# A change to a kernel

A Trainium2 kernel in raw Bass. Each change is traced through the code before it is run; then its result is given, and at the end why.

## The inputs

From the reference program:

~~~python
D_MODEL = 1024
BATCH = 1
SEQ = 512
DEPTH = 1
DEC_BATCH = 8
DEC_SEQ = 1
PAST_LEN = 4096
PAGE_SIZE = 128
MIX_WIDTH = D_MODEL
LRU_WIDTH = MIX_WIDTH // 2
LRU_HEADS = 8
LRU_HEAD_DIM = LRU_WIDTH // LRU_HEADS
CONV_WIDTH = 4
LRU_C = 8.0
MLA_WIDTH = MIX_WIDTH - LRU_WIDTH
MLA_HEADS = 8
QK_NOPE_DIM = 64
QK_ROPE_DIM = 32
QK_HEAD_DIM = QK_NOPE_DIM + QK_ROPE_DIM
V_HEAD_DIM = MLA_WIDTH // MLA_HEADS
Q_LORA_RANK = 256
KV_LORA_RANK = 128
ROPE_THETA = 10000.0
ATTN_SCALE = QK_HEAD_DIM ** -0.5
D_FF = 2816
FFN_CONV_WIDTH = 3
Q_BLOCK = 128
EPS = 1e-6
IN_COLS = 2 * LRU_WIDTH + Q_LORA_RANK + KV_LORA_RANK + QK_ROPE_DIM
IN_SPLITS = (LRU_WIDTH, 2 * LRU_WIDTH, 2 * LRU_WIDTH + Q_LORA_RANK,
             2 * LRU_WIDTH + Q_LORA_RANK + KV_LORA_RANK)
kernel_name = 'hymba_rglru_mla_convffn_adaln_step'
~~~

The reference program's inputs, by name, type and shape:

~~~text
x_prompt: float32 [1, 512, 1024]
x_sample: float32 [8, 1, 1024]
cache_kv_latent: float32 [1, 320, 128, 128]
cache_k_rope: float32 [1, 320, 128, 32]
state_lru_h: float32 [1, 8, 512]
state_lru_conv: float32 [1, 8, 3, 512]
state_ffn_conv: float32 [1, 8, 2, 5632]
page_table: int32 [8, 32]
c_prompt: float32 [1, 1024]
c_sample: float32 [8, 1024]
w_ada: float32 [1, 1024, 6144]
b_ada: float32 [1, 6144]
norm1_g: float32 [1, 1024]
w_in: float32 [1, 1024, 1440]
lru_conv_w: float32 [1, 4, 512]
lru_conv_b: float32 [1, 512]
lru_w_a: float32 [1, 8, 64, 64]
lru_b_a: float32 [1, 512]
lru_w_x: float32 [1, 8, 64, 64]
lru_b_x: float32 [1, 512]
lru_lambda: float32 [1, 512]
q_lora_norm_g: float32 [1, 256]
w_uq: float32 [1, 256, 768]
q_nope_norm_g: float32 [1, 64]
q_rope_norm_g: float32 [1, 32]
kv_lora_norm_g: float32 [1, 128]
k_rope_norm_g: float32 [1, 32]
w_ukv: float32 [1, 128, 1024]
k_nope_norm_g: float32 [1, 64]
lru_out_norm_g: float32 [1, 512]
mla_out_norm_g: float32 [1, 512]
w_o: float32 [1, 1024, 1024]
norm2_g: float32 [1, 1024]
w_up: float32 [1, 1024, 5632]
ffn_conv_w: float32 [1, 3, 5632]
ffn_conv_b: float32 [1, 5632]
w_down: float32 [1, 2816, 1024]
~~~

## The kernel

This version passes the check below. Parts that the changes do not touch are left out, as marked.

~~~python
import math
from contextlib import ExitStack
import concourse.bass as bass
from concourse import mybir
F32 = mybir.dt.float32
FR = mybir.dt.float32r
I32 = mybir.dt.int32
ALU = mybir.AluOpType
ACT = mybir.ActivationFunctionType
AX = mybir.AxisListType
RMAX = bass.bass_isa.ReduceOp.max
P = 128
D = 1024
KT = D // P
NP, NS = 512, 8
T = NP + NS
H = T // 2
LT = 4
LW = LT * P
HEADS = 8
NOPE, ROPE, VD = 64, 32, 64
QK = NOPE + ROPE
KV = 128
# ... lines 24 to 49 left out
NCONST = _c
# ... lines 51 to 78 left out
class Steps:
    def __init__(self, eng, sem):
        self.eng, self.sem, self.n, self.base = eng, sem, 0, 0
    def did(self, ins):
        ins.then_inc(self.sem, 1)
        self.n += 1
        return self.base + self.n
    def need(self, v):
        self.eng.wait_ge(self.sem, v)
    def seq(self, ins):
        self.need(self.did(ins))
    def enter(self, i, per):
        self.start, self.base, self.n, self.per = self.n, self.n + i * per, 0, per
    def leave(self, laps):
        assert self.n == self.per, (self.n, self.per)
# ... lines 94 to 125 stand in the diff
    def __init__(self, first, order):
        self.count = len(order)
        self.q, self.qms, self.qrot, self.kn, self.kms, self.vw, self.qa, self.pv = ({} for _ in range(8))
# ... lines 129 to 150 left out
GT = [4] * (NG - 1) + [1]
# ... lines 152 to 186 left out
def build(nc, t):
    with ExitStack() as ctx:
        def sb(name, shape, dt=F32):
            return ctx.enter_context(nc.sbuf_tensor(name, shape, dt))
# ... lines 191 to 195 left out
        cst = sb("cst", [P, NCONST])
# ... lines 197 to 199 left out
        xT = sb("xT", [P, KT, T])
        h_at = -(-nc.sbuf_base // 32) * 32
        hT = sb("hT", [P, KT, T])
        sq = sb("sq", [P, KT, T])
# ... lines 204 to 210 stand in the diff
        row_of = sb("row_of", [P, NS], I32)
        half_of = sb("half_of", [P, 2, NS], I32)
        UT = sb("UT", [P, 2 * FT, 10])
        FS = sb("FS", [P, 2 * FT, 2 * NS])
        rw_at = -(-nc.sbuf_base // 32) * 32
# ... lines 216 to 222 stand in the diff
        ident, ones = C("ident"), C("ones")
        def pr(name, k=0, n=1, rows=(0, P)):
            return par[rows[0]:rows[1], ROWS[name] + k:ROWS[name] + k + n]
        x_tok = RB[:, 0:4 * D].rearrange("p (a d) -> p a d", a=4)
# ... lines 227 to 239 left out
        XC = take(LT * T).rearrange("p (t n) -> p t n", t=LT)
# ... lines 241 to 249 left out
        qlT = sb("qlT", [P, 2, T])
        kvT = sb("kvT", [P, T])
        krT = sb("krT", [P, T])
# ... lines 253 to 266 left out
        QRS = sb("QRS", [P, NS, HEADS])
        OLR = sb("OLR", [HEADS, NS, KV])
        QBD = sb("QBD", [P, NS, 4, HEADS])
# ... lines 270 to 276 stand in the diff
        snd = [take(KTILES * HEADS) for _ in range(2)]
        srd = [take(KTILES * HEADS) for _ in range(2)]
        mx = [take(HEADS) for _ in range(2)]
# ... lines 280 to 282 left out
        turned = take(3 * 5 * P).rearrange("p (g n) -> p g n", g=3)
# ... lines 284 to 301 left out
        hH, hL = parts_at("normed", [P, KT, T], h_at)
        actH, actL = parts_at("hidden", [P, FT, T], rb_at)
        h2 = RB[:, 2 * FF:2 * FF + KT * T].rearrange("p (k n) -> p k n", k=KT)
        h1 = RB[:, 2092 + 2 * LT * T:2092 + 4 * LT * T].rearrange("p (k n) -> p k n", k=KT)
        h1L = nc.alloc_sbuf_tensor_at("input_low", [P, KT, T], FR, offset=rw_at + 4 * 4096)
        wiH, wiL = parts_at("input_weights", [P, 2, KT, P], behind_at)
# ... lines 308 to 324 left out
        psum_full = [sem(f"psum_full{i}") for i in range(4)]
        psum_free = [sem(f"psum_free{i}") for i in range(4)]
        def halves(j, rows=(0, P)):
            return ps[j % 4][rows[0]:rows[1], :, 0:H]
        def flat(j):
            return ps[j % 4][:, :, :].rearrange("p a b -> p (a b)")
        def two(ap):
            return ap.rearrange("p (a n) -> p a n", a=2)
        s_ident = sem("identity_in")
        s_cst = sem("other_consts_in")
# ... lines 335 to 337 left out
        s_nsum = sem("squares_added")
        s_ada = [sem(f"w_ada_in{i}") for i in range(4)]
        s_ada2 = [sem(f"w_ada_second_in{i}") for i in range(4)]
        s_hp = sem("h_scaled")
# ... lines 342 to 344 left out
        s_win = [sem(f"w_in_in{i}") for i in range(3)]
# ... lines 346 to 352 left out
        s_rs = sem("rstd_done")
# ... lines 354 to 362 left out
        s_sp = sem("softplus_done")
# ... lines 364 to 367 left out
        s_mix = sem("mixed_done")
# ... lines 369 to 378 left out
        s_wt = sem("key_projection_turned")
        s_nm = sem("row_max_done")
        s_pn = sem("probs_normed")
        s_pt = sem("page_table_in")
        s_row = sem("cache_rows_known")
        s_ada_used = sem("w_ada_chunks_used")
# ... lines 385 to 419 left out
        s_wihi = sem("input_weights_high")
        s_wilo = sem("input_weights_low")
# ... lines 422 to 429 left out
        def full(eng, j, lap=0):
            eng.wait_ge(psum_full[j % 4], j // 4 + 1 + lap)
        def claim(eng, j, lap=0):
            if j // 4 >= 1 or not isinstance(lap, int):
# ... lines 434 to 484 stand in the diff
            def head_weights(e, h):
                sp.dma_start(wuq[:, e, :, :], wq[:, :, h, :]).then_inc(s_hw[e], 16)
                sp.dma_start(wukv[:, e, :], wk[:, h, :]).then_inc(s_hw[e], 16)
# ... lines 488 to 493 left out
            for a in range(5):
                sp.wait_ge(psum_free[(J_LOUT + a) % 4], free_value(J_LOUT + a))
            sp.dma_start(t["o_kv_p"].rearrange("l b (a p) d -> p (l b a) d", p=P), otok[:, 0:4, 0:KV]).then_inc(s_out, 16)
            sp.dma_start(t["o_kr_p"].rearrange("l b (a p) d -> p (l b a) d", p=P), otok[:, 0:4, KV:KV + ROPE]).then_inc(s_out, 16)
            sp.dma_start(t["o_kv_s"].rearrange("l b s d -> (l b s) d"), otok[0:NS, 4, 0:KV]).then_inc(s_out, 16)
            sp.dma_start(t["o_kr_s"].rearrange("l b s d -> (l b s) d"), otok[0:NS, 4, KV:KV + ROPE]).then_inc(s_out, 16)
            for a in range(5, 7):
                sp.wait_ge(psum_free[(J_LOUT + a) % 4], free_value(J_LOUT + a))
            sp.dma_start(t["o_lru_h_p"].rearrange("l b w -> (l b) w"), lout[0:1, 0, :]).then_inc(s_out, 16)
# ... lines 503 to 508 stand in the diff
                head_weights(e, bass.ds(2 + e, 1))
            with sp.Fori(0, HEAD_LAPS - 1) as i:
# ... lines 511 to 534 left out
            def last_rows(r):
                for j in J_FT[2 * r:2 * r + 2]:
                    sp.wait_ge(psum_free[j % 4], free_value(j))
# ... lines 538 to 550 left out
            for n in range(5):
                sp.wait_ge(psum_free[(J_Y + n) % 4], free_value(J_Y + n))
# ... lines 553 to 559 left out
        def _(pool):
            nc.gpsimd.memset(par_rows[:, :, :], 0.0).then_inc(s_parz, 1)
            nc.gpsimd.memset(BD[:, :, :, :], 0.0).then_inc(s_bdz, 1)
            def add_squares(first, n, squares, added):
                for k in range(1, n):
                    pool.wait_ge(s_sq, squares + k + 1)
# ... lines 566 to 591 stand in the diff
                nc.gpsimd.indirect_dma_start(dst.rearrange("p c d -> p (c d)"), None, src, bass.IndirectOffsetOnAxis(ap=rows, axis=0)).then_inc(done, 16)
            def cached_keys(e, s):
                fetch(kr_[e][:, 0:PAGES, :], ck, row_of[:, s:s + 1], s_krc[e])
            def cached_latents(e, s):
# ... lines 596 to 601 stand in the diff
                cached_latents(n, n)
            for e in range(2):
# ... lines 604 to 607 left out
            def new_key(e, s):
                nc.gpsimd.tensor_copy(kr_[e][0:1, PAGES, :], newrow[0:1, s, KV:KV + ROPE]).then_inc(s_newc, 1)
            def new_latent(e, s):
                nc.gpsimd.tensor_copy(lat[e][0:1, PAGES, :], newrow[0:1, s, 0:KV]).then_inc(s_newc, 1)
# ... lines 612 to 617 left out
            def low_latents(v, g):
# ... lines 619 to 623 left out
                pool.wait_ge(psum_free[j % 4], free_value(j))
                c = 4 * P - GT[g] * P
                nc.gpsimd.tensor_tensor(latL[:, g % 3, c:4 * P], turned[:, g % 3, c:4 * P], latH[:, g % 3, c:4 * P].bitcast(F32), ALU.subtract).then_inc(s_lo, 1)
            for g in range(2):
                low_latents(1, g)
            for v in range(1, NS + 1):
                for g in range(NG):
# ... lines 631 to 639 left out
                    elif v < NS:
                        low_latents(v + 1, g + 2 - NG)
                    if 1 < v < NS and g == PV_AT:
                        full(pool, J_UNIT1 + UNIT * (v - 2) + UJ["pv", 0])
# ... lines 644 to 650 stand in the diff
            with pool.Fori(0, FT // 2) as i:
                for e in range(2):
                    for g in range(2):
                        pool.wait_ge(psum_free[(J_UP + 2 * e + g) % 4], free_value(J_UP + 2 * e + g, i))
                        nc.gpsimd.tensor_copy(UT[:, bass.ds(FT * g + 2 * i + e, 1), :], UU[e][:, g, NP:UW]).then_inc(s_ut, 1)
        @block.tensor
        def _(pe):
            mm = nc.tensor.matmul
            def tr(out, in_, n):
                return nc.tensor.transpose(out, in_, ident[0:n, 0:n])
            def both(j, lhsT, src, start, stop, rows=(0, P), lap=0):
                for h in range(2):
                    last = mm(ps[j % 4][rows[0]:rows[1], h, 0:H], lhsT, src[:, h * H:(h + 1) * H], start=start, stop=stop)
                return last
            pe.wait_ge(s_ident, 16)
            pe.wait_ge(s_x, 32)
            for k in range(KT):
                j = J_XT + k
                claim(pe, j)
                for a in range(4):
                    tr(flat(j)[:, P * a:P * a + P], x_tok[:, a, P * k:P * k + P], P)
                tr(flat(j)[:, NP:T], xs_tok[:, P * k:P * k + P], NS).then_inc(psum_full[j % 4], 1)
            claim(pe, J_C)
            pe.wait_ge(s_silu, 2)
# ... lines 675 to 697 stand in the diff
                for k in range(n):
                    pe.wait_ge(s_sq, base + k + 1)
                    last = both(j, ones, sq[:, first + k, :], k == 0, k == n - 1)
                last.then_inc(psum_full[j % 4], 1)
            def added_sum(j, tile, nth):
# ... lines 703 to 710 stand in the diff
            claim(pe, J_FPAR)
            tr(flat(J_FPAR)[:, 0:88], par_rows[0:88, 1, :], 88)
            tr(flat(J_FPAR)[:, 88:176], par_rows[0:88, 2, :], 88).then_inc(psum_full[J_FPAR % 4], 1)
            claim(pe, J_STATE)
            for k in range(LT):
                tr(flat(J_STATE)[:, 24 * k:24 * k + 24], st_tok[:, P * k:P * k + P], 24)
# ... lines 717 to 724 stand in the diff
            def three(j, wH, wL, m, srcH, srcL, k, first, final):
                for n, (w, src) in enumerate(((wH, srcH), (wH, srcL), (wL, srcH))):
                    last = both(j, w[:, m, :], src[:, k, :], first and n == 0, final and n == 2)
                return last
# ... lines 729 to 751 stand in the diff
                    j = J_GATE + g * LT + k
# ... lines 753 to 779 stand in the diff
                j = J_LOUT + a
                n = P if a < 4 else NS
                claim(pe, j)
                tr(flat(j)[0:n, 0:KV], kvT[:, P * a:P * a + n], P)
# ... lines 784 to 786 left out
            for n, (src, c0, w) in enumerate(((TA, NP - 1, 9), (XX, NP, 11))):
                j = J_LOUT + 5 + n
                claim(pe, j)
# ... lines 790 to 798 stand in the diff
                for k in range(2):
                    last = both(J.q[e], wuq[:, e, k, :], qlT[:, k, :], k == 0, k == 1, (0, QK))
                last.then_inc(psum_full[J.q[e] % 4], 1)
                claim(pe, J.kn[e], lap)
                mm(flat(J.kn[e])[0:NOPE, 0:NP], wukv[:, e, 0:NOPE], kvT[:, 0:NP], start=True, stop=True)
                tr(flat(J.kn[e])[0:NOPE, 512:512 + P], wukv[:, e, 0:NOPE], P).then_inc(psum_full[J.kn[e] % 4], 1)
            def mean_squares(J, e, pair, lap):
                claim(pe, J.qms[e], lap)
                pe.wait_ge(s_qsq, 2 * pair + e + 1)
                both(J.qms[e], C("blk", QK, (0, QK)), sq[0:QK, 2 * e, :], True, True, (0, QK)).then_inc(psum_full[J.qms[e] % 4], 1)
# ... lines 809 to 812 left out
            def rotate(J, e, pair, lap):
                claim(pe, J.qrot[e], lap)
                pe.wait_ge(s_qn, 2 * pair + e + 1)
                both(J.qrot[e], C("perm", QK, (0, QK))[:, NOPE:QK], hb[e]["q"][0:QK, :], True, True, R).then_inc(psum_full[J.qrot[e] % 4], 1)
# ... lines 817 to 821 left out
            def through_keys(J, e, pair, lap):
# ... lines 823 to 825 left out
                mm(flat(J.qa[e])[:, 0:NS], hb[e]["wt"][0:NOPE, :], hb[e]["gq"][0:NOPE, :], start=True, stop=True).then_inc(psum_full[J.qa[e] % 4], 1)
# ... lines 827 to 912 left out
            def unit(base, lap, e, s, v):
                pe.wait_ge(s_kwq, 2 * v)
                for g in range(NG):
# ... lines 916 to 922 left out
                    for n in range(GT[g]):
# ... lines 924 to 927 left out
                        at = P * (4 - GT[g] + n)
# ... lines 929 to 947 left out
            pe.wait_ge(psum_free[J_PVLAST % 4], free_value(J_PVLAST))
# ... lines 949 to 967 left out
            pe.wait_ge(psum_free[J_OL % 4], free_value(J_OL))
# ... lines 969 to 972 left out
            norm_sum(J_NMLA, LT, KT + 8)
            out_projection(1, range(LT))
            out_projection(0, range(LT, KT))
            out_projection(1, range(LT, KT))
# ... lines 977 to 983 stand in the diff
            j = J_FST
            claim(pe, j)
# ... lines 986 to 1029 left out
        def _(act):
# ... lines 1031 to 1033 left out
            def rstd(j, width, rows=(0, P), lap=0, dst=None):
                full(act, j, lap)
                dst = rs[rows[0]:rows[1], :] if dst is None else dst
                A(two(dst), halves(j, rows), ACT.Ln, bias=epsc[rows[0]:rows[1], :], scale=1.0 / width).then_inc(psum_free[j % 4], 1)
                act.wait_ge(psum_free[j % 4], free_value(j, lap))
# ... lines 1039 to 1047 left out
            A(c_th, c_tok, ACT.Tanh, scale=0.5).then_inc(s_silu, 1)
            load_rows("lru_conv_w", t["lru_conv_w"].rearrange("l w (r p) -> (l w r) p", p=P))
            for name, a, b in (("gq", "q_nope_norm_g", "q_rope_norm_g"), ("gk", "k_nope_norm_g", "k_rope_norm_g")):
                r = ROWS[name]
                act.dma_start(par_rows[r:r + 1, 0, 0:NOPE], t[a]).then_inc(s_par, 16)
                act.dma_start(par_rows[r:r + 1, 0, NOPE:QK], t[b]).then_inc(s_par, 16)
# ... lines 1054 to 1060 left out
            for r in range(4):
                act.dma_start(page_of[r:P:4, :], t["page_table"].rearrange("b n -> n b"), allow_slow_non_contiguous=True).then_inc(s_pt, 16)
            for k in range(KT):
# ... lines 1064 to 1077 stand in the diff
            for k in range(KT):
                act.wait_ge(s_hp, k + 1)
# ... lines 1080 to 1094 stand in the diff
                    j = J_GATE + g * LT + k
                    full(act, j)
                    A(two(dst[:, k, :]), halves(j), ACT.Tanh, bias=small[:, 20 + 4 * g + k:21 + 4 * g + k],
# ... lines 1098 to 1103 stand in the diff
            for k in range(LT):
                A(TA[:, k, :], TA[:, k, :], ACT.Tanh, bias=small[:, 28 + k:29 + k], scale=small[:, 28 + k:29 + k]).then_inc(s_ta, 1)
            def gate_branch(k):
                j = J_WIN[LT + k]
# ... lines 1108 to 1119 left out
            A(TA[:, :, :], TA[:, :, :], ACT.Exp, scale=0.5).then_inc(s_lru, 1)
            rstd(J_NQ, QL, dst=sq[:, 0, :]).then_inc(s_rs, 1)
            rstd(J_NKV, KV, dst=sq[:, 1, :]).then_inc(s_rs, 1)
            rstd(J_KR[0], 1, (NOPE, QK), dst=sq[NOPE:QK, 2, :]).then_inc(s_rs, 1)
            gate_branch(2)
            gate_branch(3)
            for k in range(LT):
                act.wait_ge(psum_free[J_WIN[LT + k] % 4], free_value(J_WIN[LT + k]))
# ... lines 1128 to 1130 left out
            for k in range(LT):
                A(sq[:, 4 + k, :], XC[:, k, :], ACT.Square).then_inc(s_sq, 1)
            rstd(J_NLRU, LW).then_inc(s_rs, 1)
            def copy_out(j, dst, src, lap=0):
                full(act, j, lap)
                A(dst, src, ACT.Copy).then_inc(psum_free[j % 4], 1)
                act.wait_ge(psum_free[j % 4], free_value(j, lap))
            def projected(J, e, lap):
                q, k = hb[e]["q"][0:QK, :], hb[e]["k"][0:NOPE, :]
                copy_out(J.q[e], two(q), halves(J.q[e], (0, QK)), lap)
                A(sq[0:QK, 2 * e, :], q, ACT.Square).then_inc(s_qsq, 1)
# ... lines 1142 to 1144 left out
                act.wait_ge(psum_free[J.kn[e] % 4], free_value(J.kn[e], lap))
                A(sq[0:NOPE, 4 + 2 * e, 0:NP], k, ACT.Square).then_inc(s_ksq, 1)
            def head_rstd(J, e, lap):
                rstd(J.qms[e], 1, (0, QK), lap, sq[0:QK, 2 * e + 1, :]).then_inc(s_qrs, 1)
# ... lines 1149 to 1151 left out
                act.wait_ge(psum_free[J.kms[e] % 4], free_value(J.kms[e], lap))
                A(r, r, ACT.Exp, scale=-0.5).then_inc(s_krs, 1)
            def head_probs(J, e, pair):
                for n in range(4):
                    j = J.s[e][n]
# ... lines 1157 to 1162 stand in the diff
                j = J.pv[e]
                full(act, j, lap)
                A(hT[VD * e:VD * e + VD, bass.ds(LT + pair, 1), 0:NP].rearrange("p o n -> p (o n)"),
# ... lines 1166 to 1192 left out
            def rstd_keys(e, v):
                act.wait_ge(s_sqr, KTILES * v)
                A(ssd[e], ssd[e], ACT.Ln, bias=epsc, scale=1.0 / NOPE).then_inc(s_act2, 1)
                act.wait_ge(s_act2, v)
                A(ssd[e], ssd[e], ACT.Exp, scale=-0.5).then_inc(s_drs, 1)
# ... lines 1198 to 1307 left out
            for m in range(1, KT):
                down_high(m)
                if m >= 3 and m % 2 == 1:
                    if m > 3:
                        act.wait_ge(s_kept, 16 * (m - 3))
                    for n in (m - 3, m - 2):
                        j, w = J_FT[n], ft_width(n)
                        full(act, j)
                        A(ft_tok[:, D * (n % 2):D * (n % 2) + w], flat(j)[0:10, 0:w], ACT.Copy).then_inc(psum_free[j % 4], 1)
# ... lines 1317 to 1321 left out
        def _(dve):
            V = nc.vector
            st = Steps(dve, s_dve)
            MUL, ADD, SUB = ALU.mult, ALU.add, ALU.subtract
            def copy_out(j, dst, src, ready=None):
                full(dve, j)
                V.tensor_copy(dst, src).then_inc(psum_free[j % 4], 1)
# ... lines 1329 to 1342 stand in the diff
                V.tensor_copy(xT[:, k, :], flat(j)[:, 0:T]).then_inc(psum_free[j % 4], 1)
                if k == 3:
# ... lines 1345 to 1363 stand in the diff
            dve.wait_ge(s_sp, 2)
            u, z, acc, z2 = small[:, 8:12], small[:, 12:16], small[:, 16:20], small[:, 40:44]
            st.seq(V.tensor_scalar(acc, u, 2.0, None, ADD))
            st.seq(V.reciprocal(acc, acc))
# ... lines 1368 to 1374 left out
            st.seq(V.tensor_scalar(small[:, 36:40], small[:, 36:40], 0.0, None, ALU.max))
            st.seq(V.tensor_tensor(acc, acc, small[:, 36:40], ADD))
            st.did(V.tensor_scalar(small[:, 28:32], acc, 4.0, None, MUL))
            st.did(V.tensor_scalar(small[:, 32:36], acc, -4.0, None, MUL))
# ... lines 1379 to 1387 stand in the diff
            for n in range(2):
                dve.wait_ge(psum_free[J_COL[n] % 4], free_value(J_COL[n]))
            st.seq(V.tensor_scalar(gmod[:, :, :], modT[:, KT:2 * KT, :], 1.0, None, ADD))
            V.tensor_tensor(gmod[:, :, :], gmod[:, :, :], pr("norm1_g", 0, KT).unsqueeze(2).to_broadcast([P, KT, 9]), MUL).then_inc(s_gain, 1)
# ... lines 1392 to 1396 left out
            def split_normed(whole, low, base):
                for k in range(KT):
                    dve.wait_ge(s_h, base + k + 1)
                    V.tensor_copy(hH[:, k, :], whole[:, k, :]).then_inc(s_hhi, 1)
                    dve.wait_ge(s_hhi, base + k + 1)
                    V.tensor_tensor(low[:, k, :], whole[:, k, :], hH[:, k, :].bitcast(F32), SUB).then_inc(s_hlo, 1)
            split_normed(h1, h1L, 0)
            full(dve, J_WIN[0])
            v = st.did(V.memset(XX[:, :, 0:3], 0.0))
            for k in range(LT):
# ... lines 1407 to 1412 stand in the diff
                    w = pr("lru_conv_w", 4 * tap + k)
                    x = XX[:, k, tap:tap + NP]
                    if tap == 0:
                        dve.wait_ge(psum_free[J_WIN[k] % 4], free_value(J_WIN[k]))
# ... lines 1417 to 1421 left out
            for tap in range(4):
                w = pr("lru_conv_w", 4 * tap, 4).unsqueeze(2).to_broadcast([P, LT, NS])
                x = st4[:, :, :, tap] if tap < 3 else XX[:, :, 3 + NP:3 + T]
                st.seq(V.tensor_tensor(tmp, x, w, MUL))
                other = pr("lru_conv_b", 0, 4).unsqueeze(2).to_broadcast([P, LT, NS]) if tap == 0 else dec
                ins = V.tensor_tensor(dec, tmp, other, ADD)
                if tap < 3:
# ... lines 1429 to 1434 stand in the diff
            dve.wait_ge(s_xc, 4)
# ... lines 1436 to 1441 stand in the diff
            st.seq(V.memset(TA[:, :, 0:1], 1.0))
            st.seq(V.scalar_tensor_tensor(TI[:, :, :], TI[:, :, :], 0.5, TA[:, :, :], MUL, MUL))
            for k in range(LT):
                v = st.did(V.tensor_tensor_scan(TA[:, k, 0:NP], AA[:, k, 0:NP], TI[:, k, 0:NP], 0.0, MUL, ADD))
            v = st.did(V.tensor_tensor(TA[:, :, NP:T], AA[:, :, NP:T], h04, MUL))
            st.need(v)
            V.tensor_tensor(TA[:, :, NP:T], TA[:, :, NP:T], TI[:, :, NP:T], ADD).then_inc(s_lrud, 1)
            dve.wait_ge(s_lrud, 1)
            dve.wait_ge(s_rs, 2)
            for k in range(2):
                V.scalar_tensor_tensor(qlT[:, k, :], qlT[:, k, :], pr("q_lora_norm_g", k), sq[:, 0, :], MUL, MUL).then_inc(s_ql, 1)
            dve.wait_ge(s_rs, 3)
            V.scalar_tensor_tensor(kvT[:, :], kvT[:, :], pr("kv_lora_norm_g"), sq[:, 1, :], MUL, MUL).then_inc(s_kvn, 1)
            dve.wait_ge(s_rs, 4)
# ... lines 1456 to 1461 stand in the diff
            V.tensor_tensor(two(qrot[NOPE:QK, :]), halves(j, R), two(C("sin", T, R)), MUL).then_inc(psum_free[j % 4], 1)
# ... lines 1463 to 1478 stand in the diff
                full(dve, j)
                V.tensor_copy(otok[0:n, a, :], flat(j)[0:n, 0:KV + ROPE]).then_inc(psum_free[j % 4], 1)
            for n, w in enumerate((9, 11)):
# ... lines 1482 to 1490 stand in the diff
            def normed(e, pair):
                q, k = hb[e]["q"][0:QK, :], hb[e]["k"][0:NOPE, :]
                nth = 2 * pair + e + 1
                dve.wait_ge(s_qrs, nth)
                V.scalar_tensor_tensor(q, q, pr("gq", 0, 1, (0, QK)), sq[0:QK, 2 * e + 1, :], MUL, MUL).then_inc(s_qn, 1)
                dve.wait_ge(s_krs, nth)
                V.scalar_tensor_tensor(k, k, pr("gk", 0, 1, N0), sq[0:NOPE, 5 + 2 * e, 0:NP], MUL, MUL).then_inc(s_kn, 1)
                dve.wait_ge(s_qn, nth)
                V.tensor_scalar(hb[e]["gq"][0:NOPE, :], hb[e]["q"][0:NOPE, NP:T], pr("gk", 0, 1, N0), None, MUL).then_inc(s_gq, 1)
            def rotated(J, e, pair, lap):
# ... lines 1501 to 1503 left out
                V.tensor_tensor(two(qrot[NOPE:QK, :]), halves(j, R), two(C("sin", T, R)), MUL).then_inc(psum_free[j % 4], 1)
                st.seq(V.tensor_tensor(qr, qr, C("cos", T, R), MUL))
                dve.wait_ge(psum_free[j % 4], free_value(j, lap))
                st.seq(V.tensor_tensor(qr, qr, qrot[NOPE:QK, :], ADD))
                V.tensor_copy(QRS[NOPE:QK, :, bass.ds(2 * pair + e, 1)], hb[e]["q"][NOPE:QK, NP:T].unsqueeze(2)).then_inc(s_qr, 1)
            def through_keys(J, e, pair, lap):
                j = J.qa[e]
                full(dve, j, lap)
                V.tensor_copy(QA[:, :, bass.ds(2 * pair + e, 1)], flat(j)[:, 0:NS].unsqueeze(2)).then_inc(psum_free[j % 4], 1)
            def row_max(J, e, pair, lap):
                b = hb[e]
                for n in range(4):
# ... lines 1516 to 1518 left out
                    V.tensor_tensor(d, d, C("mask"), ADD).then_inc(s_msk, 1)
# ... lines 1520 to 1569 left out
            for n in range(4):
                rows = slice(ROPE * n, ROPE * n + ROPE)
                ins = V.tensor_copy(QBD[rows, :, n, :], src[rows, :, :])
# ... lines 1573 to 1789 left out
~~~

## The check

Each version is built for the chip and then run in the instruction-level simulator with its race detector on. The run must end, and the outputs must be finite and agree with the reference within bounds. A version can fail by a data race, a semaphore race, a deadlock, NaN or inf, wrong values, a read of memory that it has not written, or a refusal by the build. The simulator fills memory that was never written with NaN and refuses most reads of bytes that still belong to an earlier tile.

## Change 1, to the kernel above

~~~diff
--- before.py
+++ after.py
@@ -94,32 +94,25 @@
         self.n, self.base = self.start + laps * self.per, 0
 J_XT = 0
 J_C = J_XT + KT
-J_ROW = [J_C + 1]
-J_PAR = J_ROW[0] + 1
+J_PAR = J_C + 1
 J_FPAR = J_PAR + 1
 J_STATE = J_FPAR + 1
 J_N1 = J_STATE + 1
-J_ROW.append(J_N1 + 1)
+J_ROW = [J_N1 + 1, J_N1 + 2]
 J_COL = [J_ROW[1] + 1, J_ROW[1] + 2]
-J_IN = J_COL[1] + 1
 WIN_ORDER = [0, 1, 2, 3, 8, 9, 10, 11, 4, 5, 6, 7]
-N_KR = WIN_ORDER.index(11)
-J_GATE = J_IN + 8
-J_WIN = {m: J_IN + n + (8 if n >= 8 else 0) + (3 if n >= 10 else 0) for n, m in enumerate(WIN_ORDER)}
-J_NQ = J_WIN[5] + 1
-J_NKV = J_NQ + 1
-J_KR = [J_NKV + 1, J_WIN[7] + 1]
-J_ROW.append(J_KR[1] + 1)
-J_ROW.append(J_ROW[2] + 1)
-J_COL.append(J_ROW[3] + 1)
-J_NLRU = J_COL[2] + 1
-J_ROW.append(J_NLRU + 1)
-J_COL.append(J_ROW[4] + 1)
-J_LOUT = J_COL[3] + 1
-J_ROW.append(J_LOUT + 7)
-J_COL.append(J_ROW[5] + 1)
-J_COL.append(J_COL[4] + 1)
-J_HEAD = J_COL[5] + 1
+IN_ORDER = (["w0", "r2", "w1", "w2", "w3", "r3", "w4", "c2", "w5"] + [f"g{n}" for n in range(8)]
+            + ["w6", "r4", "w7", "c3", "w8", "w9", "nq", "nkv", "kr0", "r5", "w10", "c4", "w11", "kr1", "c5"])
+J_IN = {name: J_COL[1] + 1 + n for n, name in enumerate(IN_ORDER)}
+J_GATE = J_IN["g0"]
+J_WIN = {m: J_IN[f"w{n}"] for n, m in enumerate(WIN_ORDER)}
+J_ROW += [J_IN[f"r{n}"] for n in range(2, 6)]
+J_COL += [J_IN[f"c{n}"] for n in range(2, 6)]
+J_NQ, J_NKV = J_IN["nq"], J_IN["nkv"]
+J_KR = [J_IN["kr0"], J_IN["kr1"]]
+J_LOUT = J_COL[5] + 1
+J_NLRU = J_LOUT + 7
+J_HEAD = J_NLRU + 1
 RB_SIZE = 13200
 POFF = [0, P, 3 * P, 6 * P]
 class HeadJobs:
@@ -204,7 +197,7 @@
         rs = sb("rs", [P, T])
         modT = sb("modT", [P, 48, 9])
         gmod = sb("gmod", [P, KT, 9])
-        cT = sb("cT", [P, KT, 9])
+        cT = sb("cT", [P, KT, 32])
         small = sb("small", [P, 64])
         d8 = sb("d8", [P, KT, NS])
         page_of = sb("page_of", [P, NS], I32)
@@ -216,7 +209,7 @@
         RW = sb("RW", [P, 12288])
         rb_at = -(-nc.sbuf_base // 32) * 32
         RB = sb("RB", [P, RB_SIZE])
-        ring = RW[:, 0:8192].rearrange("p (c k n) -> p c k n", c=4, k=KT)
+        ring = RW[:, 0:8192].rearrange("p (c k n) -> p c k n", c=4, k=2)
         RA = RW[:, 8256:11328].rearrange("p (c k n) -> p c k n", c=3, k=KT)
         def C(name, w=P, rows=(0, P)):
             return cst[rows[0]:rows[1], CC[name]:CC[name] + w]
@@ -270,7 +263,8 @@
         OL = sb("OL", [P, NS, HEADS])
         rden = sb("rden", [HEADS, 1])[:, :]
         wkn = sb("wkn", [P, HEADS * NOPE])
-        newrow = sb("newrow", [1, NS, KV + ROPE])
+        new_all = sb("newrow", [P, NS * (KV + ROPE)])
+        newrow = new_all[0:1, :].rearrange("p (s d) -> p s d", s=NS)
         o = 0
         sqd = [take(512), qrot[:, 0:512], krT[:, 0:512]]
         ssd = [take(KTILES * HEADS) for _ in range(2)]
@@ -434,51 +428,57 @@
                 eng.wait_ge(psum_free[j % 4], j // 4 + lap)
         def free_value(j, lap=0):
             return j // 4 + 1 + lap
-        def split_tiles(n):
-            return n + 1 - (n >= N_KR)
         def chunk_used(eng, c):
             if c % 4 == 3:
                 full(eng, J_ROW[c // 4])
             else:
                 eng.wait_ge(s_ada_used, 3 * (c // 4) + c % 4 + 1)
-        hflat = hT[:, :, :].rearrange("p k n -> p (k n)")
-        def rows9(n):
-            return hflat[0:9, 2080 + D * (n % 2):2080 + D * (n % 2) + D]
+        def rows_of(n):
+            return new_all[:, 256 * (n % 2):256 * (n % 2) + 256]
         block = ctx.enter_context(nc.Block())
         @block.sync
         def _(sp):
             x3 = t["x_prompt"].rearrange("b (a p) d -> p (b a) d", p=P)
             sp.dma_start(x_tok, x3).then_inc(s_x, 16)
-            sp.dma_start(cst[:, 0:P], t["consts"][:, 0:P]).then_inc(s_ident, 16)
+            sp.dma_start(cst[:, 0:2 * P], t["consts"][:, 0:2 * P]).then_inc(s_ident, 16)
             sp.dma_start(xs_tok, t["x_sample"].rearrange("b s d -> (b s) d")).then_inc(s_x, 16)
             sp.dma_start(c_tok[0:1, :], t["c_prompt"]).then_inc(s_c, 16)
             sp.dma_start(c_tok[1:9, :], t["c_sample"]).then_inc(s_c, 16)
-            wa = t["w_ada"].rearrange("l (k p) (c n) -> p (l k) c n", p=P, n=256)
-            for c in range(4):
-                sp.dma_start(ring[:, c, :, :], wa[:, :, c, :]).then_inc(s_ada[c], 16)
-                if c == 1:
-                    sp.dma_start(cst[:, P:NCONST], t["consts"][:, P:NCONST]).then_inc(s_cst, 16)
-            for c in range(4):
-                chunk_used(sp, c)
-                sp.dma_start(ring[:, c, :, :], wa[:, :, 4 + c, :]).then_inc(s_ada[c], 16)
+            wa = t["w_ada"].rearrange("l (k p) n -> p (l k) n", p=P)
+            def modulation(c, slot, done):
+                n, q = c // 4, c % 4
+                sp.dma_start(ring[:, slot, :, :], wa[:, 2 * q:2 * q + 2, D * n:D * n + D]).then_inc(done, 16)
+            for c in range(8):
+                if c >= 4:
+                    chunk_used(sp, c - 4)
+                modulation(c, c % 4, s_ada[c % 4])
+            sp.dma_start(cst[:, 2 * P:NCONST], t["consts"][:, 2 * P:NCONST]).then_inc(s_cst, 16)
+            def later_modulation(c):
+                chunk_used(sp, 4 + c if c < 2 else 6 + c)
+                modulation(8 + c, c % 2, s_ada2[c % 2])
             wi = t["w_in"].rearrange("l (k p) n -> p (l k) n", p=P)
             def w_in(n):
                 m = WIN_ORDER[n]
-                w = P if m < 11 else ROPE
-                if n == N_KR + 3:
-                    full(sp, J_WIN[WIN_ORDER[N_KR]])
-                elif n >= 3:
-                    sp.wait_ge(s_wilo, split_tiles(n - 3))
-                sp.dma_start(RA[:, n % 3, :, 0:w], wi[:, :, P * m:P * m + w]).then_inc(s_win[n % 3], 16)
+                at, w = (0, P) if m < 11 else (NOPE, ROPE)
+                if n >= 3:
+                    sp.wait_ge(s_wilo, n - 2)
+                sp.dma_start(RA[:, n % 3, :, at:at + w], wi[:, :, P * m:P * m + w]).then_inc(s_win[n % 3], 16)
             for n in range(3):
                 w_in(n)
+            for c in range(2):
+                later_modulation(c)
             sp.wait_ge(s_bdz, 1)
             for g, name in enumerate(("lru_w_a", "lru_w_x")):
                 w = t[name].rearrange("l (t e) i j -> (l e) i t j", e=2)
                 for e in range(2):
                     sp.dma_start(BD[64 * e:64 * e + 64, g, :, 64 * e:64 * e + 64], w[e]).then_inc(s_bd, 16)
-            for n in range(3, 12):
+            for n, chunks in ((3, ()), (4, (2, 3)), (5, (4,)), (6, (5,)), (7, (6, 7)), (8, (8,)), (9, (9,)), (10, (10, 11)),
+                              (11, (12,))):
                 w_in(n)
+                for c in chunks:
+                    later_modulation(c)
+            for c in range(13, 16):
+                later_modulation(c)
             full(sp, J_WIN[7])
             wq = t["w_uq"].rearrange("l (k p) (h n) -> p (l k) h n", p=P, h=HEADS)
             wk = t["w_ukv"].rearrange("l p (h n) -> p (l h) n", h=HEADS)
@@ -503,6 +503,7 @@
             sp.dma_start(t["o_lru_h_s"].rearrange("l b w -> (l b) w"), lout[1:9, 0, :]).then_inc(s_out, 16)
             sp.dma_start(t["o_lru_conv_p"].rearrange("l b r w -> (l b r) w"), lout[0:3, 1, :]).then_inc(s_out, 16)
             sp.dma_start(t["o_lru_conv_s"][0, :, 2, :], lout[3:11, 1, :]).then_inc(s_out, 16)
+            full(sp, J_COL[5])
             sp.dma_start(newrow[0:1, :, :], otok[0:NS, 4, :]).then_inc(s_new, 16)
             for e in range(2):
                 full(sp, HEAD_FIRST.vw[e])
@@ -566,26 +567,14 @@
                     if k > 1:
                         pool.wait_ge(s_nsum, added + k - 1)
                     nc.gpsimd.tensor_tensor(sq[:, first, :], sq[:, first, :], sq[:, first + k, :], ALU.add).then_inc(s_nsum, 1)
-            add_squares(0, KT, 0, 0)
-            wa = t["w_ada"].rearrange("l (k p) (c n) -> p (l k) c n", p=P, n=256)
-            def second_chunk(c):
-                chunk_used(pool, 4 + c)
-                nc.gpsimd.dma_start(ring[:, c % 4, :, :], wa[:, :, 8 + c, :]).then_inc(s_ada2[c % 4], 16)
             def in_low(n):
-                pool.wait_ge(s_wihi, split_tiles(n))
+                pool.wait_ge(s_wihi, n + 1)
                 nc.gpsimd.tensor_tensor(wiL[:, n % 2, :, :], RA[:, n % 3, :, :], wiH[:, n % 2, :, :].bitcast(F32), ALU.subtract).then_inc(s_wilo, 1)
-            for c in range(2):
-                second_chunk(c)
             for n in range(12):
-                if n != N_KR:
-                    in_low(n)
+                in_low(n)
             full(pool, J_WIN[7])
             nc.gpsimd.memset(QBD[:, :, :, :], 0.0).then_inc(s_bdz, 1)
-            for c in range(2, 8):
-                second_chunk(c)
-            add_squares(4, LT, KT + 4, KT - 1)
-            for c in range(8, 16):
-                second_chunk(c)
+            add_squares(4, LT, KT + 4, 0)
             cl = t["cache_kv_latent"].rearrange("l n (r k) d -> (l n r) (k d)", r=8)
             ck = t["cache_k_rope"].rearrange("l n (r k) d -> (l n r) (k d)", r=4)
             def fetch(dst, src, rows, done):
@@ -596,6 +585,7 @@
                 for n in range(2):
                     fetch(lat[e][:, n * PAGES // 2:(n + 1) * PAGES // 2, :], cl, half_of[:, n, s:s + 1], s_lat[n][e])
             full(pool, J_ROW[5])
+            full(pool, J_WIN[7])
             pool.wait_ge(s_row, 3)
             for n in range(2):
                 cached_keys(n, n)
@@ -644,7 +634,7 @@
                         cached_latents(v % 2, v)
                         new_latent(v % 2, v)
             all_max(1, NS)
-            add_squares(0, KT - 1, KT + 12, KT - 1 + LT - 1)
+            add_squares(0, KT - 1, KT + 12, LT - 1)
             pool.wait_ge(s_rs, 7)
             for k in range(KT // 2, KT):
                 nc.gpsimd.tensor_tensor(h2[:, k, 0:NP], xT[:, k, 0:NP], rs[:, 0:NP], ALU.mult).then_inc(s_hq, 1)
@@ -675,23 +665,28 @@
             for k in range(KT):
                 last = tr(flat(J_C)[:, 9 * k:9 * k + 9], c_tok[:, P * k:P * k + P], 9)
             last.then_inc(psum_full[J_C % 4], 1)
+            def mod_chunk(n, q, arrived):
+                j = J_ROW[n]
+                if q == 0:
+                    claim(pe, j)
+                pe.wait_ge(*arrived)
+                for kk in range(2):
+                    k = 2 * q + kk
+                    for g in range(4):
+                        last = mm(flat(j)[32 * g:32 * g + 32, 0:256], cT[:, k, :], ring[:, q if n < 2 else q % 2, kk, 256 * g:256 * g + 256],
+                                  start=(k == 0), stop=(k == KT - 1))
+                last.then_inc(s_ada_used if q < 3 else psum_full[j % 4], 1)
             def mod_rows(n):
-                j = J_ROW[n]
-                claim(pe, j)
-                for c in range(4):
-                    if n < 2:
-                        pe.wait_ge(s_ada[c], 16 * (n + 1))
-                    else:
-                        pe.wait_ge(s_ada2[c], 16 * (n - 1))
-                    for k in range(KT):
-                        last = mm(flat(j)[0:9, 256 * c:256 * c + 256], cT[:, k, :], ring[:, c, k, :], start=(k == 0), stop=(k == KT - 1))
-                    last.then_inc(s_ada_used if c < 3 else psum_full[j % 4], 1)
+                for q in range(4):
+                    mod_chunk(n, q, (s_ada[q], 16 * (n + 1)))
+            def later_chunk(c):
+                mod_chunk(2 + c // 4, c % 4, (s_ada2[c % 2], 16 * (c // 2 + 1)))
             def mod_columns(n):
                 j = J_COL[n]
                 claim(pe, j)
                 pe.wait_ge(psum_free[J_ROW[n] % 4], free_value(J_ROW[n]))
-                for m in range(8):
-                    last = tr(flat(j)[:, 9 * m:9 * m + 9], rows9(n)[:, P * m:P * m + P], 9)
+                for m in range(2):
+                    last = tr(flat(j)[:, P * m:P * m + P], rows_of(n)[:, P * m:P * m + P], P)
                 last.then_inc(psum_full[j % 4], 1)
             def norm_sum(j, n, base, first=0):
                 claim(pe, j)
@@ -703,8 +698,6 @@
                 claim(pe, j)
                 pe.wait_ge(s_nsum, nth)
                 both(j, ones, sq[:, tile, :], True, True).then_inc(psum_full[j % 4], 1)
-            pe.wait_ge(psum_free[J_C % 4], free_value(J_C))
-            mod_rows(0)
             claim(pe, J_PAR)
             pe.wait_ge(s_par, 16 * 21)
             tr(flat(J_PAR)[:, 0:NROWS], par_rows[0:NROWS, 0, :], NROWS).then_inc(psum_full[J_PAR % 4], 1)
@@ -717,8 +710,9 @@
             for k in range(LT):
                 last = tr(flat(J_STATE)[:, 96 + NS * k:96 + NS * k + NS], h0_tok[:, P * k:P * k + P], NS)
             last.then_inc(psum_full[J_STATE % 4], 1)
-            pe.wait_ge(s_cst, 16)
-            added_sum(J_N1, 0, KT - 1)
+            norm_sum(J_N1, KT, 0)
+            pe.wait_ge(psum_free[J_C % 4], free_value(J_C))
+            mod_rows(0)
             mod_rows(1)
             mod_columns(0)
             mod_columns(1)
@@ -729,23 +723,20 @@
             def w_in(n):
                 m = WIN_ORDER[n]
                 j = J_WIN[m]
-                rows = (0, P) if m < 11 else (NOPE, QK)
-                w = P if m < 11 else ROPE
                 claim(pe, j)
-                if n == N_KR:
-                    pe.wait_ge(s_win[n % 3], 16 * (n // 3 + 1))
-                else:
-                    pe.wait_ge(s_wilo, split_tiles(n))
+                pe.wait_ge(s_wilo, n + 1)
                 for k in range(KT):
                     if n == 0:
                         pe.wait_ge(s_hlo, k + 1)
-                    if n == N_KR:
-                        last = both(j, RA[:, n % 3, k, 0:w], h1[:, k, :], k == 0, k == KT - 1, rows)
-                    else:
-                        last = three(j, wiH[:, n % 2, :, :], wiL[:, n % 2, :, :], k, hH, h1L, k, k == 0, k == KT - 1)
+                    last = three(j, wiH[:, n % 2, :, :], wiL[:, n % 2, :, :], k, hH, h1L, k, k == 0, k == KT - 1)
                 last.then_inc(psum_full[j % 4], 1)
-            for n in range(8):
+            for n, chunks in ((0, (0, 1)), (1, (2,)), (2, (3,)), (3, (4, 5)), (4, (6,))):
                 w_in(n)
+                for c in chunks:
+                    later_chunk(c)
+            mod_columns(2)
+            w_in(5)
+            later_chunk(7)
             pe.wait_ge(s_bd, 64)
             for g in range(2):
                 for k in range(LT):
@@ -753,27 +744,35 @@
                     claim(pe, j)
                     pe.wait_ge(s_xc, k + 1)
                     both(j, BD[:, g, k, :], XC[:, k, :], True, True).then_inc(psum_full[j % 4], 1)
+            w_in(6)
+            later_chunk(8)
+            later_chunk(9)
+            w_in(7)
+            later_chunk(10)
+            mod_columns(3)
             w_in(8)
+            later_chunk(11)
             w_in(9)
             norm_sum(J_NQ, 2, KT)
             norm_sum(J_NKV, 1, KT + 2, 2)
+            pe.wait_ge(s_cst, 16)
             R = (NOPE, QK)
             j = J_KR[0]
             claim(pe, j)
             pe.wait_ge(s_sq, KT + 4)
             both(j, C("blk", QK, R)[:, NOPE:QK], sq[NOPE:QK, 3, :], True, True, R).then_inc(psum_full[j % 4], 1)
+            later_chunk(12)
+            later_chunk(13)
             w_in(10)
+            later_chunk(14)
+            mod_columns(4)
             w_in(11)
+            later_chunk(15)
             j = J_KR[1]
             claim(pe, j)
             pe.wait_ge(s_kr, 1)
             both(j, C("perm", QK, R)[:, NOPE:QK], krT[NOPE:QK, :], True, True, R).then_inc(psum_full[j % 4], 1)
-            mod_rows(2)
-            mod_rows(3)
-            mod_columns(2)
-            added_sum(J_NLRU, 4, KT - 1 + LT - 1)
-            mod_rows(4)
-            mod_columns(3)
+            mod_columns(5)
             pe.wait_ge(s_kr, 2)
             pe.wait_ge(s_kvn, 1)
             for a in range(5):
@@ -790,9 +789,7 @@
                 for k in range(LT):
                     last = tr(flat(j)[0:w, P * k:P * k + P], src[:, k, c0:c0 + w], P)
                 last.then_inc(psum_full[j % 4], 1)
-            mod_rows(5)
-            mod_columns(4)
-            mod_columns(5)
+            added_sum(J_NLRU, 4, LT - 1)
             def project(J, e, pair, lap):
                 pe.wait_ge(s_hw[e], 32 * (pair + 1))
                 claim(pe, J.q[e], lap)
@@ -977,7 +974,7 @@
             for m in range(2, KT):
                 out_projection(m, range(KT))
             claim(pe, J_N2)
-            pe.wait_ge(s_nsum, KT - 1 + LT - 1 + KT - 2)
+            pe.wait_ge(s_nsum, LT - 1 + KT - 2)
             both(J_N2, ones, sq[:, 0, :], True, False)
             pe.wait_ge(s_sq, 2 * KT + 12)
             both(J_N2, ones, sq[:, KT - 1, :], False, True).then_inc(psum_full[J_N2 % 4], 1)
@@ -1064,14 +1061,14 @@
                 j = J_XT + k
                 act.wait_ge(psum_free[j % 4], free_value(j))
                 A(sq[:, k, :], xT[:, k, :], ACT.Square).then_inc(s_sq, 1)
-            act.wait_ge(s_sp, 1)
-            A(small[:, 8:12], small[:, 4:8], ACT.Exp, scale=-1.0).then_inc(s_sp, 1)
             def in_high(n):
                 act.wait_ge(s_win[n % 3], 16 * (n // 3 + 1))
                 if n >= 2:
                     full(act, J_WIN[WIN_ORDER[n - 2]])
                 A(wiH[:, n % 2, :, :], RA[:, n % 3, :, :], ACT.Copy).then_inc(s_wihi, 1)
             rstd(J_N1, D).then_inc(s_rs, 1)
+            act.wait_ge(s_sp, 1)
+            A(small[:, 8:12], small[:, 4:8], ACT.Exp, scale=-1.0).then_inc(s_sp, 1)
             in_high(0)
             in_high(1)
             act.wait_ge(s_gain, 1)
@@ -1080,15 +1077,16 @@
                 A(h1[:, k, 0:NP], h1[:, k, 0:NP], ACT.Identity, bias=modT[:, k, 0:1], scale=gmod[:, k, 0:1]).then_inc(s_h, 1)
             for n in range(2, 6):
                 in_high(n)
-            for m, dst in ((8, qlT[:, 0, :]), (9, qlT[:, 1, :]), (10, kvT[:, :]), (11, krT[NOPE:QK, :])):
+            def latent(m, dst):
                 j = J_WIN[m]
                 rows = (0, P) if m < 11 else (NOPE, QK)
                 full(act, j)
                 A(two(dst), halves(j, rows), ACT.Copy).then_inc(psum_free[j % 4], 1)
                 act.wait_ge(psum_free[j % 4], free_value(j))
                 A(sq[rows[0]:rows[1], m - 8, :], dst, ACT.Square).then_inc(s_sq, 1)
-                if m != 9:
-                    in_high({8: 6, 10: 8, 11: 9}[m])
+            latent(8, qlT[:, 0, :])
+            in_high(6)
+            latent(9, qlT[:, 1, :])
             act.wait_ge(s_sp, 3)
             for g, dst in ((0, TA), (1, TI)):
                 for k in range(LT):
@@ -1098,6 +1096,11 @@
                       scale=0.5).then_inc(psum_free[j % 4], 1)
             for k in range(LT):
                 act.wait_ge(psum_free[(J_GATE + k) % 4], free_value(J_GATE + k))
+            in_high(7)
+            latent(10, kvT[:, :])
+            in_high(8)
+            latent(11, krT[NOPE:QK, :])
+            in_high(9)
             for k in range(LT):
                 v = st.did(A(AA[:, k, :], TA[:, k, :], ACT.Exp, bias=small[:, 32 + k:33 + k], scale=small[:, 32 + k:33 + k]))
             st.need(v)
@@ -1157,6 +1160,7 @@
                     act.wait_ge(s_nm, 8 * pair + 4 * e + n + 1)
                     A(hb[e]["p"][:, POFF[n]:POFF[n] + P * (n + 1)], flat(j)[:, 0:P * (n + 1)], ACT.Exp,
                       bias=hb[e]["nm"][:, n:n + 1], scale=SCALE, accum_out=hb[e]["l"][:, n:n + 1]).then_inc(psum_free[j % 4], 1)
+            act.wait_ge(s_mix, LT)
             for e in range(2):
                 projected(HEAD_FIRST, e, 0)
             def mixed(J, e, pair, lap):
@@ -1329,14 +1333,19 @@
                 dve.wait_ge(psum_free[j % 4], free_value(j))
             def mod_rows(n):
                 full(dve, J_ROW[n])
-                V.tensor_copy(rows9(n), flat(J_ROW[n])[0:9, :]).then_inc(psum_free[J_ROW[n] % 4], 1)
+                V.tensor_copy(rows_of(n), flat(J_ROW[n])[:, 0:256]).then_inc(psum_free[J_ROW[n] % 4], 1)
             def mod_columns(n):
                 j, m = J_COL[n], 8 * n
                 full(dve, j)
-                V.tensor_tensor(modT[:, m:m + 8, :], flat(j)[:, 0:72].rearrange("p (m n) -> p m n", n=9),
-                                pr("b_ada", m, 8).unsqueeze(2).to_broadcast([P, 8, 9]), ADD).then_inc(psum_free[j % 4], 1)
+                turned = flat(j)[:, 0:2 * P].rearrange("p (b g i) -> p b g i", b=2, g=4)
+                for b in range(2):
+                    ins = V.tensor_tensor(modT[:, m + b:m + 8:2, :], turned[:, b, :, 0:9],
+                                          pr("b_ada", m, 8)[:, b:8:2].unsqueeze(2).to_broadcast([P, 4, 9]), ADD)
+                    st.did(ins) if b == 0 else ins.then_inc(psum_free[j % 4], 1)
+                st.need(st.n)
             st.did(V.memset(small[:, 0:1], EPS))
             st.did(V.memset(small[:, 1:2], 0.0))
+            st.seq(V.memset(cT[:, :, :], 0.0))
             for k in range(KT):
                 j = J_XT + k
                 full(dve, j)
@@ -1345,19 +1354,16 @@
                     dve.wait_ge(s_silu, 1)
                     V.scalar_tensor_tensor(c_tok, c_th, 1.0, c_tok, ADD, MUL).then_inc(s_silu, 1)
             full(dve, J_C)
-            V.tensor_scalar(cT[:, :, :], flat(J_C)[:, 0:72].rearrange("p (k n) -> p k n", n=9), 0.5, None, MUL).then_inc(psum_free[J_C % 4], 1)
-            mod_rows(0)
+            V.tensor_scalar(cT[:, :, 0:9], flat(J_C)[:, 0:72].rearrange("p (k n) -> p k n", n=9), 0.5, None, MUL).then_inc(psum_free[J_C % 4], 1)
             copy_out(J_PAR, par[:, :], flat(J_PAR)[:, 0:NROWS])
             copy_out(J_FPAR, fpar[:, :], flat(J_FPAR)[:, 0:8 * FT])
             full(dve, J_STATE)
             st.did(V.tensor_copy(stT[:, :], flat(J_STATE)[:, 0:96]))
             V.tensor_copy(h0T[:, :], flat(J_STATE)[:, 96:128]).then_inc(psum_free[J_STATE % 4], 1)
-            dve.wait_ge(s_cst, 16)
-            dve.wait_ge(s_pt, 64)
-            V.tensor_scalar(row_of[:, :], page_of[:, :], 4.0, C("quarter", 1), MUL, ADD).then_inc(s_row, 1)
-            dve.wait_ge(s_row, 1)
-            for n in range(2):
-                V.tensor_scalar(half_of[:, n, :], row_of[:, :], 2.0, float(n), MUL, ADD).then_inc(s_row, 1)
+            dve.wait_ge(s_rs, 1)
+            for k in range(KT):
+                V.tensor_tensor(h1[:, k, 0:NP], xT[:, k, 0:NP], rs[:, 0:NP], MUL).then_inc(s_hp, 1)
+            mod_rows(0)
             lam = pr("lru_lambda", 0, 4)
             st.seq(V.tensor_scalar(small[:, 36:40], lam, -1.0, None, MUL))
             V.tensor_tensor(small[:, 4:8], small[:, 36:40], lam, ALU.max).then_inc(s_sp, 1)
@@ -1379,9 +1385,6 @@
             v = st.did(V.tensor_scalar(small[:, 20:24], pr("lru_b_a", 0, 4), 0.5, None, MUL))
             st.need(v)
             V.tensor_scalar(small[:, 24:28], pr("lru_b_x", 0, 4), 0.5, None, MUL).then_inc(s_sp, 1)
-            dve.wait_ge(s_rs, 1)
-            for k in range(KT):
-                V.tensor_tensor(h1[:, k, 0:NP], xT[:, k, 0:NP], rs[:, 0:NP], MUL).then_inc(s_hp, 1)
             mod_rows(1)
             mod_columns(0)
             mod_columns(1)
@@ -1407,6 +1410,8 @@
                 j = J_WIN[k]
                 full(dve, j)
                 V.tensor_copy(two(XX[:, k, 3:3 + T]), halves(j)).then_inc(psum_free[j % 4], 1)
+                if k == 2:
+                    mod_rows(2)
             st.need(v)
             for tap in range(4):
                 for k in range(LT):
@@ -1429,6 +1434,14 @@
                     st.seq(ins)
                 else:
                     ins.then_inc(s_xc, 4)
+            mod_columns(2)
+            mod_rows(3)
+            dve.wait_ge(s_cst, 16)
+            dve.wait_ge(s_pt, 64)
+            V.tensor_scalar(row_of[:, :], page_of[:, :], 4.0, C("quarter", 1), MUL, ADD).then_inc(s_row, 1)
+            dve.wait_ge(s_row, 1)
+            for n in range(2):
+                V.tensor_scalar(half_of[:, n, :], row_of[:, :], 2.0, float(n), MUL, ADD).then_inc(s_row, 1)
             for k in range(LT):
                 j = J_GATE + LT + k
                 dve.wait_ge(psum_free[j % 4], free_value(j))
@@ -1436,6 +1449,8 @@
             v = st.did(V.scalar_tensor_tensor(TI[:, :, :], TI[:, :, :], 1.0, XC[:, :, :], ADD, MUL))
             dve.wait_ge(s_ta, 4)
             V.tensor_scalar(TA[:, :, :], TA[:, :, :], 1e-18, None, ALU.max).then_inc(s_tiny, 1)
+            mod_columns(3)
+            mod_rows(4)
             dve.wait_ge(s_lru, 1)
             V.scalar_tensor_tensor(TA[:, :, :], TA[:, :, :], LN2, sq[:, 4:8, :], ADD, SUB).then_inc(s_tiny, 1)
             dve.wait_ge(s_lru, 2)
@@ -1456,6 +1471,8 @@
             R = (NOPE, QK)
             kr = krT[NOPE:QK, :]
             V.scalar_tensor_tensor(kr, kr, pr("gk", 0, 1, R), sq[NOPE:QK, 2, :], MUL, MUL).then_inc(s_kr, 1)
+            mod_columns(4)
+            mod_rows(5)
             dve.wait_ge(s_kr, 1)
             j = J_KR[1]
             full(dve, j)
@@ -1463,16 +1480,9 @@
             st.seq(V.tensor_tensor(kr, kr, C("cos", T, R), MUL))
             dve.wait_ge(psum_free[j % 4], free_value(j))
             V.tensor_tensor(kr, kr, qrot[NOPE:QK, :], ADD).then_inc(s_kr, 1)
+            mod_columns(5)
             dve.wait_ge(s_g, 1)
             V.tensor_tensor(XC[:, :, :], TA[:, :, :], GG[:, :, :], MUL).then_inc(s_lrud, 1)
-            mod_rows(2)
-            mod_rows(3)
-            mod_columns(2)
-            dve.wait_ge(s_rs, 5)
-            for k in range(LT):
-                V.scalar_tensor_tensor(hT[:, k, :], XC[:, k, :], pr("lru_out_norm_g", k), rs[:, :], MUL, MUL).then_inc(s_mix, 1)
-            mod_rows(4)
-            mod_columns(3)
             for a in range(5):
                 j = J_LOUT + a
                 n = P if a < 4 else NS
@@ -1482,9 +1492,10 @@
                 j = J_LOUT + 5 + n
                 full(dve, j)
                 V.tensor_copy(lout[0:w, n, :], flat(j)[0:w, 0:LW]).then_inc(psum_free[j % 4], 1)
-            mod_rows(5)
-            mod_columns(4)
-            mod_columns(5)
+            dve.wait_ge(s_rs, 5)
+            for k in range(LT):
+                V.scalar_tensor_tensor(hT[:, k, :], XC[:, k, :], pr("lru_out_norm_g", k), rs[:, :], MUL, MUL).then_inc(s_mix, 1)
+            dve.wait_ge(s_mix, LT)
             for e in range(2):
                 V.tensor_copy(hb[e]["k"][NOPE:QK, :], krT[NOPE:QK, 0:NP]).then_inc(s_krk, 1)
             N0 = (0, NOPE)
~~~

### Trace

1. Hunks, in order.
- Job table: J_ROW, J_COL, J_WIN, J_NQ, J_NKV, J_KR, J_LOUT and J_NLRU renumbered; N_KR dropped.
- cT goes to 32 columns; ring to 4 slots x 2 k-tiles x 1024; newrow becomes row 0 of new_all.
- split_tiles and rows9 go; rows_of(n) is in new_all.
- SP: consts split at 2P; all w_ada loads issued here; w_in for m=11 lands in columns 64:96; full(J_COL[5]) before the newrow DMA.
- Pool: first add_squares and w_ada loads go; in_low for all n; s_nsum bases drop by 7.
- PE: mod_chunk on four quadrants, new order, N1 by norm_sum, NLRU after LOUT.
- ACT: s_sp moved, latents 10 and 11 after the gates, s_mix wait.
- DVE: cT memset, split modT add, h1 and row_of moved, mod calls spread out, mix after LOUT.

2. Job numbers. J_C=8, PAR=9, FPAR=10, STATE=11, N1=12, ROW=13,14, COL=15,16. Then w0=17, r2=18, w1=19, w2=20, w3=21, r3=22, w4=23, c2=24, w5=25, g0..g7=26..33, w6=34, r4=35, w7=36, c3=37, w8=38, w9=39, nq=40, nkv=41, kr0=42, r5=43, w10=44, c4=45, w11=46, kr1=47, c5=48, LOUT=49..55, NLRU=56, HEAD=57. The old table also gave HEAD=57 (COL5=56), so later slots and counts are unchanged. PE claims follow exactly this order; a row job is claimed at q=0 and completed a few jobs later, but always before job j+4 is claimed: r2 ends after w2 (20), r3 after w5 (25), r4 after w8 (38), r5 after w11 (46).

3. Accumulation. `start=(k == 0)` on `flat(j)[32*g:32*g+32, 0:256]`: could one group's clear hit another? The Trainium skill's PSUM page gives the zero region as one bank x the quadrants written; each g owns one quadrant, so four open groups are independent. Interleaved w_in jobs use other slots. The four start partitions 0/32/64/96 are legal column tiles, and M=32 fills each quadrant. cT columns 9:32 are read: `st.seq(V.memset(cT[:, :, :], 0.0))` writes them before the J_C scaling, whose increment PE awaits.

4. Index mapping. Row column 256g+128b+p goes to partition 32g+i, column 128b+p. The two 128x128 transposes put it at out[p, 128b+32g+i], and `"p (b g i)"` reads it back. The k-tile is 2g+b: `modT[:, m + b:m + 8:2, :]` and `pr("b_ada", m, 8)[:, b:8:2]`, four entries each. Correct. `st.need(st.n)` runs with base 0, before any enter in the prelude.

5. rows_of reuse. mod_rows(2) follows DVE mod_columns(0), mod_rows(3) follows 1, mod_rows(4) follows 2 and mod_rows(5) follows 3; each mod_columns waits full(J_COL), so the transposes have read. The newrow DMA waits full(J_COL[5]), after all reads.

6. Ring. Chunks 4..7 wait for chunks 0..3. later c=0,1 wait chunk_used(4),(5), the previous holders of slots 0,1; c>=2 waits 6+c, which is later chunk c-2. PE reads q%2, equal to c%2. s_ada2[c%2] reaches 16*(c//2+1), and the next DMA on that semaphore waits until PE has used the last, so counts cannot mix. Does h1L clash? It starts 16384 bytes into RW and spans 16640 bytes: elements 4096..8256, exactly slots 2,3 up to RA. DVE writes it after mod_columns(1), hence after chunks 6,7; later chunks use slots 0,1 only.

7. m=11 tile (n=7, slot 1). in_high copies the full slot; columns outside 64:96 hold n=4's finite data. The product fills 128 rows, and latent reads 64:96. n=7 is loaded after s_wilo>=5, so in_low(4) has read. PE no longer reads RA or h1. wiH/wiL slots are guarded by full(J_WIN[n-2]).

8. Could SP deadlock?
- w_in(4) needs s_wilo 2; later 2,3 need s_ada_used 7,8, chunks 0,1 after w0.
- w_in(5): in_low(2), from w0. later 4: chunk 2. w_in(6): from w1. later 5: full(J_ROW[2]), chunk 3, whose load was already issued.
- w_in(7): from w2; later 6,7: chunks 4,5 after w3.
- w_in(8): in_high(5). later 8: chunk 6 after w4. w_in(9): in_high(6), after latent(8). later 9: chunk 7.
- w_in(10): in_high(7), after the gates. later 10,11: s_ada_used 13,14, chunks 8,9 after w6.
- w_in(11): in_high(8). later 12: chunk 10; 13: full(J_ROW[4]), chunk 11 after w8; 14,15: chunks 12,13.
Every wait names work whose inputs are issued already.

9. Cross-engine slots. g0 (26) needs r3 freed: DVE mod_rows(3), after chunk 7, which precedes the gates. w9 (39) needs r4 freed: DVE mod_rows(4) sits after s_ta, which ACT gives after in_high(9); that needs only w7 and n=9's load. nkv (41) needs c3 freed, also there. kr0 (42) needs gate_branch(0), r5 needs gate_branch(1), w10 needs rstd(NQ), which follows s_tiny from DVE after mod_rows(4). kr1 (47) needs r5 freed: DVE does mod_rows(5) before full(J_KR[1]). c5 (48) needs gate_branch(2). LOUT claims c4, w11, kr1, c5 in turn. No cycle. The places of in_high(10) and (11) are left out.

10. ACT/DVE start. ACT rstd(N1) precedes its s_sp 1 wait; DVE waits s_rs 1 before giving s_sp 1. No cycle. h1 goes into RB at 6252..10412 earlier; s_rs 1 follows J_N1 on PE, after all token, parameter and state transposes, so whichever of that transposed staging lies there has been read by PE.

11. Squares. N1 waits s_sq 1..8. Latents give 9..12, matching NQ (9,10), NKV (11), KR (12). Pool adds for k=1..3 wait 14..16, give s_nsum 3, as added_sum wants. The final wait LT-1+KT-2=9 matches 3+6. ACT overwrites sq only after rstd(N1).

12. Constants. PE uses ones under s_ident, whose DMA covers columns 0:256. The offset of "ones" is in left-out lines. blk and perm come after `pe.wait_ge(s_cst, 16)`; quarter, cos and sin after DVE's wait.

13. Mix moved behind LOUT. It reads XC and rs; NLRU (56) claims 52, freed by DVE's LOUT copies. ACT awaits s_mix before projecting, so XC, TA and XX are read first. DVE waits s_mix as well. Where otok and lout lie is left out, so an overlap with XC cannot be settled. No SP wait up to the newrow DMA depends on the mix.

14. Space: cT grows 736 bytes per partition; new_all takes 5120, as [1, ...] already did by partition padding. Small.

15. Weighing: no printed line yields a fault. The riskiest access is the later w_ada chunks arriving in ring slots beside the live h1L; `modulation(8 + c, c % 2, s_ada2[c % 2])` with chunk_used closes it. The residue is the left-out placement of ones, otok and lout, and the left-out places of in_high(10) and (11). The forecast is a pass.

Verdict before the run: it passes the check (chance of passing: 80 in 100).

### Result

The version passed the check. It also gave the right result on a Trainium2 chip.

## Why change 1 passed

A near version failed with a data race:

~~~text
RaceCondition: Single-core race (core 0)
WRITE(RB) without proper synchronization with prior op READ(RB) which is DVE instruction #151, but this WRITE is only synchronized with DVE instructions through #149.
Prior Instruction I-7180 : DVE TensorScalarPtr wait:S[rstd_done]>=5 out=[dt.float32@hT_set:[[4160, 128], [1, 520]]] in=[dt.float32@RB_set+4172:[[13200, 128], [1, 520]], dt.float32@par_set+91:[[109, 128], [1, 1]], dt.float32@rs_set:[[520, 128], [1, 520]]] op0=AluOpType.mult reverse0=False op1=AluOpType.mult reverse1=False apply_transpose=False is_tensor_scalar_addr=False is_scalar_tensor_tensor=True is_tensor_tensor_scan=False negate_second_output=False  update:S[mixed_done]++1
[cut]
~~~

From that version to this one:

~~~diff
--- before.py
+++ after.py
@@ -1161,4 +1161,5 @@
                     A(hb[e]["p"][:, POFF[n]:POFF[n] + P * (n + 1)], flat(j)[:, 0:P * (n + 1)], ACT.Exp,
                       bias=hb[e]["nm"][:, n:n + 1], scale=SCALE, accum_out=hb[e]["l"][:, n:n + 1]).then_inc(psum_free[j % 4], 1)
+            act.wait_ge(s_mix, LT)
             for e in range(2):
                 projected(HEAD_FIRST, e, 0)
~~~

The easiest place to break was the mix, `V.scalar_tensor_tensor(hT[:, k, :], XC[:, k, :], ...)`. The change moves it behind the LOUT copies, to just before the head phase.

In the kernel before the change, DVE issued the mix before those copies. Head jobs start at 57, and job 57's slot needs job 53 freed. There, 53 was the last LOUT copy, behind the mix, so a wait on the freed slot also covered the read of `XC`. Now 53 is LOUT+4, whose copy DVE issues before the mix. A freed slot therefore says nothing about that read.

`act.wait_ge(s_mix, LT)` restores the order: ACT starts `projected(HEAD_FIRST, e, 0)` only after four mix increments.

The near version lacks only that line. Its message names the unprotected read: in `RB_set+4172`, out `hT_set` with no offset (k=0), wait `rstd_done>=5`, update `mixed_done`. The later write to RB is synchronized with DVE only through #149, while the read is #151. The writer is cut off. It is likely one of ACT's copies in `projected`, since the added wait on ACT is the only difference; the printed squares there write `sq`, a separate tensor.

The deciding rule comes from the message and the code: a write over bytes another engine reads must be ordered after that read, for example by a wait, direct or through other engines, on a semaphore that this read, or a later compute instruction of its engine, increments.

The trace in hindsight. The forecast was right. Step 13 decided it: it saw the mix moved behind LOUT and named ACT's `s_mix` wait as what lets `XC` be read before projecting. Step 15 ranked the `ring` slots beside `h1L` as the riskiest access instead; the near run points to step 13's place. Recounted and correct: job 57 for the head, RB 6252..10412 for `h1`, RW 4096..8256 for `h1L`, and 3+6=9 for `s_nsum`. Steps 9, 12 and 13 left open in_high(10) and (11), the offset of "ones", and the place of `otok` and `lout`. The pass settles these for the checker, and the correct chip run shows no harm there.

To carry over. When a read of a shared buffer is moved behind the copies whose slot releases used to cover it, check that the next writer of those bytes on another engine is still ordered after it, for example by a wait, direct or through other engines, on a semaphore raised by that read itself or by a later compute instruction of its engine.
